# A change to a kernel

A Trainium2 kernel in raw Bass. Each change is traced through the code before it is run; then its result is given, and at the end why.

## The inputs

From the reference program:

~~~python
D_MODEL = 1024
BATCH = 1
SEQ = 256
DEPTH = 2
DEC_BATCH = 8
DEC_SEQ = 1
PAST_LEN = 256
PAGE_SIZE = 128
D_POOL = D_MODEL // 2
POOL_WINDOWS = (2, 4, 8, 16)
POOL_GROUP = D_POOL // len(POOL_WINDOWS)
POOL_HIST = max(POOL_WINDOWS) - 1
D_CONV = D_MODEL // 2
CONV_WIDTH = 3
HEAD_DIM = 64
N_HEADS = D_MODEL // HEAD_DIM
N_KV = 4
GROUP = N_HEADS // N_KV
D_ATTN = N_HEADS * HEAD_DIM
D_KV = N_KV * HEAD_DIM
ROT_DIM = HEAD_DIM // 4
ROPE_THETA = 500000.0
CMP_LEN = 32
CMP_STRIDE = 16
SEL_LEN = 64
N_SEL = 8
WINDOW = 512
Q_BLOCK = 64
FORCE_SCORE = 1.0e4
LN_EPS = 1e-5
ALPHA = (2 * DEPTH) ** 0.25
BETA = (8 * DEPTH) ** -0.25
IN_SIZES = (D_POOL, D_POOL,
            D_CONV, D_CONV, D_CONV, D_CONV,
            D_ATTN, D_KV, D_KV, D_KV, D_KV, D_KV, D_KV, 3 * N_HEADS, D_ATTN,
            3 * D_MODEL)
D_IN = sum(IN_SIZES)
kernel_name = 'nsa_pool_conv_gated_hybrid_step'
~~~

The reference program's inputs, by name, type and shape:

~~~text
x_prompt: float32 [1, 256, 1024]
x_sample: float32 [8, 1, 1024]
cache_k_cmp: float32 [2, 20, 128, 4, 64]
cache_v_cmp: float32 [2, 20, 128, 4, 64]
cache_k_sel: float32 [2, 20, 128, 4, 64]
cache_v_sel: float32 [2, 20, 128, 4, 64]
page_table: int32 [8, 2]
state_k_win: float32 [2, 8, 256, 4, 64]
state_v_win: float32 [2, 8, 256, 4, 64]
state_pool: float32 [2, 8, 15, 512]
state_conv: float32 [2, 8, 2, 512]
w_in: float32 [2, 1024, 9776]
pool_w: float32 [2, 4, 128, 128]
pool_scale: float32 [2, 512]
conv_w: float32 [2, 3, 512]
cmp_pe: float32 [2, 2, 32, 64]
cmp_w: float32 [2, 2, 2048, 64]
proj_a: float32 [2, 512, 1024]
proj_b: float32 [2, 512, 1024]
proj_c: float32 [2, 1024, 1024]
w_out: float32 [2, 1024, 1024]
ln_g: float32 [2, 1024]
ln_b: float32 [2, 1024]
~~~

## The kernel

This version passes the check below. Parts that the changes do not touch are left out, as marked.

~~~python
from contextlib import ExitStack
import numpy as np
import concourse.bass as bass
from concourse import mybir
F32 = mybir.dt.float32
F32R = mybir.dt.float32r
BF16 = mybir.dt.bfloat16
I32 = mybir.dt.int32
ALU = mybir.AluOpType
ACT = mybir.ActivationFunctionType
AX_X = mybir.AxisListType.X
P = 128
DEPTH = 2
D_MODEL = 1024
SEQ = 256
NB = 8
T = SEQ + NB
PAST = 256
KEYS = PAST + 1
HD = 64
HEADS = 16
PAIRS = HEADS // 2
GP = 2
R = 4
CT = 16
TAPS = 32
CMP_CACHED = NB * 2 * 4 * P // 2
CMP_OWN = 2 * 4 * SEQ // 2
NC = 15
KT8 = D_MODEL // P
ALPHA = (2 * DEPTH) ** 0.25
EPS = 1e-5
QK = HD ** -0.5
MASKED = -1.0e30
FLOOR = -1.0e29
WINDOWS = (2, 4, 8, 16)
HIST = 15
KC, VC, KS, KW, VS, VW, Q, NG = 0, 2, 4, 6, 8, 10, 12, 20
PU, CB, CC, CX, PZ, CZ, AZ = 21, 25, 29, 33, 37, 41, 45
KEPT = 53
LATE = 38
Y_A_HI, Y_B_HI, Y_C_HI, M_HI = VS, CZ, KC, AZ
LATE_PV = 46
ROPED = [KS, KS + 1, KW, KW + 1] + list(range(Q, Q + 8))
ROPE_PAIRS = [KS, KW] + list(range(Q, Q + 8, 2))
ROPE_AFTER = [8, 10, 16, 17, 19, 20]
RING = 5
WARM = 11
PRM = {}
# ... lines 50 to 53 left out
    _at += _n
N_PRM = _at
CST = {}
_at = 0
for _name, _n in (("rope_c", T), ("rope_s", T), ("cmp_c", CT), ("cmp_s", CT), ("ident", P), ("perm", P),
                  ("causal", P), ("cmp_mask", 2 * CT), ("own_row", NB), ("own_head", 4 * P),
                  ("inv_count", 4 * CT), ("gate_head", HEADS), ("gate_type", 3),
                  ("own_pick", GP * 2 * HD)):
    CST[_name] = (_at, _n)
    _at += _n
N_CST = _at
ST_PP, ST_PS, ST_CP, ST_CS, N_ST = 0, 60, 540, 548, 612
def make_order(l):
    order = []
    for n in range(21):
        order.append(("dense", n))
        if l and n in (2, 3):
            order.append(("pre_out", n - 2))
        if n in ROPE_AFTER:
            order.append(("rope", ROPE_AFTER.index(n)))
        if n in (9, 10):
            order.append(("cmp_swap", n - 9))
        if n == 13:
            order += [("v_rows", 0), ("v_rows", 1)]
        if n == 15:
            order.append(("v_new_in", 0))
        if n == 18:
            order.append(("v_new", 0))
    order += [("cmp_k", 0), ("gates", 0), ("cmp_v", 0), ("cmp_sum", 0), ("cmp_sum", 1), ("dense", 21),
              ("cmp_rope", 0), ("cmp_vrows", 0), ("dense", 22), ("cmp_scores", 0), ("dense", 23), ("cmp_soft", 0),
              ("dense", 24)]
    nxt = 25
    for p in range(PAIRS):
        order.append(("scores", p))
        if p == 0:
            order.append(("cmp_turn", 0))
        for g2 in range(2):
            u = 2 * p + g2
            if p > 0:
                order.append(("turn", u - 2))
            order.append(("exp", u))
            if g2:
                order.append(("scale", u - 1))
            order.append(("dense", nxt))
            nxt += 1
            if g2 and p > 0:
                order.append(("pv", p - 1))
            if g2:
                order.append(("scale", u))
            if u in POOL_AFTER:
                order.append(("pool", POOL_AFTER.index(u)))
    order += [("turn", HEADS - 2), ("one_cmp_scores", 0), ("one_scores", 0), ("dense", 41), ("turn", HEADS - 1),
              ("dense", 42), ("pv", PAIRS - 1), ("one_turn", 0), ("conv", 0), ("dense", 43), ("one_pv", 0), ("conv", 1),
              ("dense", 44), ("conv", 2), ("dense", 45), ("one_scores", 1), ("dense", 46), ("one_turn", 1),
              ("one_cmp_turn", 0), ("conv", 3), ("dense", 47), ("one_pv", 1), ("silu", 0), ("mix", 0),
              ("dense", 48), ("one_out", 0), ("silu", 1), ("mix", 1), ("dense", 49), ("conv", 4), ("mix", 2),
              ("dense", 50), ("y", 0), ("mix", 3), ("dense", 51), ("y_high", 0), ("y", 2),
              ("dense", 52), ("y_high", 1), ("y_rest", 0), ("y_high", 2)]
    for n in range(3 * GATE_RING):
        order.append(("gate", n))
        order += [[("y_rest", 1), ("y_rest", 2), ("y", 3)], [("y_high", 3)], [("y_rest", 3), ("y", 4)],
                  [("y_high", 4)], [("y_rest", 4), ("y", 5)], [("y_high", 5)], [("y_rest", 5)], [], []][n]
    for i in range(KT8):
        if i >= GATE_RING:
            order += [("gate", 3 * i + j) for j in range(3)]
        order.append(("merge", i))
    for i in range(KT8):
        order.append(("out", i))
        if i:
            order.append(("mean", i - 1))
    if l == DEPTH - 1:
        return order + [("mean", KT8 - 1), ("warm", 0), ("squares", 0), ("norm", 0)]
    order += [("pre_k", 0), ("mean", KT8 - 1), ("pre_k", 1), ("pre_k", 2), ("squares", 0)]
    order += [("pre_k", t) for t in range(3, KT8)] + [("pre_v", t) for t in range(KT8)]
    return order + [("norm", 0)]
POOL_AFTER = (1, 3, 4, 6, 7, 9, 10, 12)
GATE_RING = 3
Y_PARTS = [(CB, Y_B_HI, 4), (PU, Y_A_HI, 4)] + [(Q + 2 * n, Y_C_HI + 2 * n, 2) for n in range(4)]
ORDERS = [make_order(l) for l in range(DEPTH)]
STEPS = [(l, step, i) for l in range(DEPTH) for step, i in ORDERS[l]]
_silu = [s for s in ORDERS[0] if s[0] == "silu" or s[0] == "dense" and s[1] >= AZ]
SIGMOIDS, SIGMOIDS_BEFORE = len(_silu), {s: n + 1 for n, s in enumerate(_silu)}
SLOTS_OF_STEP = {"dense": 1, "cmp_k": 1, "cmp_v": 1, "gate": 1, "merge": 2, "out": 1, "pre_k": 1, "pre_v": 1}
COMPRESS = ("cmp_k", "cmp_v", "pre_k", "pre_v")
SLOT_OF, SLOTS, SPLIT_SLOTS = {}, 0, []
for _l, _step, _i in STEPS:
    if _step in SLOTS_OF_STEP and not (_step in ("pre_k", "pre_v") and _i):
        SLOT_OF[_l, _step, _i] = SLOTS
        if _step not in COMPRESS:
            SPLIT_SLOTS += range(SLOTS, SLOTS + SLOTS_OF_STEP[_step])
        SLOTS += SLOTS_OF_STEP[_step]
SPLIT_NO = {n: d for d, n in enumerate(SPLIT_SLOTS)}
SPLITS = len(SPLIT_SLOTS)
HI_RING = 3
D0, D1, SA, SB, PT0, PT1, OT, MI = range(8)
def banks_of(l, step, i):
    if step in ("pre_k", "pre_v"):
        return [] if i else [(PT0, PT1)[step == "pre_v"]]
    if l and step in ("cmp_k", "cmp_v"):
        return [(SB, PT0)[step == "cmp_v"]]
    if step == "dense":
        return [i % 2]
    if step == "gate":
        return [(KEPT + i) % 2]
    if step == "merge":
        return [SA, SB, PT0] if i % 2 == 0 else [PT1, OT, MI]
    if step == "out":
        return [(KEPT + 3 * KT8 + i) % 2]
# ... lines 162 to 179 left out
    return {"v_new": [SB], "cmp_k": [SA, SB], "gates": [MI],
            "cmp_v": [OT, PT0], "cmp_rope": [MI],
            "cmp_vrows": [SB], "cmp_scores": [SA], "cmp_turn": [PT0], "one_cmp_scores": [SB],
            "one_cmp_turn": [MI], "one_out": [MI]}.get(step, [])
def plan_fills():
    fill, total = {}, [0] * 8
    for l, step, i in STEPS:
        for j, b in enumerate(banks_of(l, step, i)):
            total[b] += 1
            fill[l, step, i, j] = (b, total[b])
    return fill
FILL = plan_fills()
BY_SLOT = set(SLOTS_OF_STEP)
def filled_count(l, step, i, j):
    bank, k = FILL[l, step, i, j]
    return bank, sum(1 for (_, s, _, _), (b, m) in FILL.items() if b == bank and m <= k and s not in BY_SLOT)
def plan_splits():
    split = {}
    for l, step, i in STEPS:
        if (l, step, i) in SLOT_OF and step not in COMPRESS:
            used = [SPLIT_NO[SLOT_OF[l, step, i] + j] for j in range(SLOTS_OF_STEP[step])]
            split[l, step, i] = [d + 2 for d in used if d + 2 < SPLITS]
    for l in range(DEPTH):
        for p in range(PAIRS):
            split[l, "scores", p] = split.pop((l, "dense", 25 + 2 * p))
        split[l, "norm", 0] = split[l, "out", KT8 - 1]
        split[l, "out", KT8 - 1], split[l, "out", KT8 - 2] = split[l, "out", KT8 - 2], []
    return split
SPLIT_AT = plan_splits()
SWAP_AFTER = {SLOT_OF[l, "dense", n + 1]: (l, n) for l in range(DEPTH) for n in [KC, VC] + ROPE_PAIRS}
PARAMS_AT = {SLOT_OF[l, "dense", RING]: l for l in range(DEPTH)}
ROPE_Z = [0, 2, 0, 2, 4, 6]
VECTOR_STEPS = 95
def trunk(nc, x_in, weights, params, consts, pages, kcmp, vcmp, ksel, vsel, kwin, vwin,
          y_out, kv_out, state_out, kwin_out, vwin_out):
    n_pool = kcmp.shape[1]
    with ExitStack() as ctx:
        def sb(name, shape, dt=F32):
            return ctx.enter_context(nc.sbuf_tensor(name, shape, dt))
        def sem(name):
            return ctx.enter_context(nc.semaphore(name))
        bank = [ctx.enter_context(nc.psum_tensor(f"bank{b}", [P, 512], F32)) for b in range(8)]
        def shared(name, shape, at, dt=F32R):
            return nc.alloc_sbuf_tensor_at(name, shape, dt, offset=at)
        x_hi = sb("x_hi", [P, KT8, T], F32R)
# ... lines 225 to 243 left out
        ones = sb("ones", [P, P])
        eps = sb("eps", [P, 1])
# ... lines 246 to 254 left out
        vc_one = sb("vc_one", [P, GP, P])
        bias = sb("bias", [P, 2])
        tmp = sb("tmp", [P, 3, 288])
        c_max = sb("c_max", [P, 32])
        c_sum = sb("c_sum", [P, 32])
# ... lines 260 to 264 left out
        p_cmp = sb("p_cmp", [P, CT])
        p_cmp_x = sb("p_cmp_x", [P, NB, CT])
        p_tail = sb("p_tail", [P, 2, NB])
        one_max = sb("one_max", [P, 3])
        one_sum = sb("one_sum", [P, 3])
        p_cmp_t = sb("p_cmp_t", [P, P])
        p_tail_t = sb("p_tail_t", [2 * NB, P])
        pu_one = sb("pu_one", [P, 4, NB, HIST + 1])
        pu_sum = sb("pu_sum", [P, 4, NB])
        hc_one = sb("hc_one", [P, 4, 3, NB])
        state = sb("state", [P, N_ST])
        rstd = sb("rstd", [P, T])
        NE = HIST + SEQ
        hf = h[:, LATE:KEPT, :].rearrange("p a t -> p (a t)")
        sum_a = hf[:, 0:4 * NE].rearrange("p (g t) -> p g t", g=4)
        sum_b = hf[:, 4 * NE:8 * NE].rearrange("p (g t) -> p g t", g=4)
        pc_t = hf[:, 8 * NE:8 * NE + GP * SEQ].rearrange("p (g t) -> p g t", g=GP)
        vc_at = 8 * NE + GP * SEQ
        vc_bd = hf[:, vc_at:vc_at + GP * R * P].rearrange("p (g r n) -> p g r n", g=GP, r=R)
        halves = hf[:, 0:2 * 10 * 4 * CT].rearrange("p (v s g c) -> p v s g c", v=2, s=10, g=4)
        zf = z[:, :, :].rearrange("p a t -> p (a t)")
        mf = m[:, :, :].rearrange("p a t -> p (a t)")
        q_pad = zf[:, 0:NB * GP * 32].rearrange("p (b g n) -> p b g n", b=NB, g=GP)
        pu_ext = mf[:, 0:4 * NE].rearrange("p (g t) -> p g t", g=4)
        hc_ext = mf[:, 0:4 * (2 + SEQ)].rearrange("p (g t) -> p g t", g=4)
# ... lines 290 to 301 left out
        def c(name):
            at, n = CST[name]
            return cst[:, at:at + n]
        def pr(name, i=0, n=None):
            at, size = PRM[name]
            return prm[:, at + i:at + i + (size if n is None else n)]
# ... lines 308 to 325 left out
        vector_step = sem("vector_step")
# ... lines 327 to 336 left out
        max_ready, probs_ready = sem("max_ready"), sem("probs_ready")
        early_odd = sem("early_odd_scores")
        q_pad_clear, q_pad_ready = sem("q_pad_clear"), sem("q_pad_ready")
        k_new_ready = sem("k_new_ready")
        one_max_ready, one_exped, one_probs = sem("one_max_ready"), sem("one_exped"), sem("one_probs")
        sel_v_used = sem("sel_v_used")
        sigmoids = sem("sigmoids")
        pooled, convolved = sem("pooled"), sem("convolved")
        y_ready = sem("y_ready")
        y_hi_ready, y_split = sem("y_hi_ready"), sem("y_split")
        m_hi_ready, m_split = sem("m_hi_ready"), sem("m_split")
        merged, squared, std_ready = sem("merged"), sem("squared"), sem("std_ready")
        mean_ready, squared_sum, centered = sem("mean_ready"), sem("squared_sum"), sem("centered")
        state_ready, state_staged = sem("state_ready"), sem("state_staged")
        pool_goes = sem("pool_goes")
        kv_stored, state_stored, win_copied, y_stored = (
            sem("kv_stored"), sem("state_stored"), sem("win_copied"), sem("y_stored"))
        block = ctx.enter_context(nc.Block())
        def wait_slot(eng, l, step, i, j=None):
            s = SLOT_OF[l, step, i] + (SLOTS_OF_STEP[step] - 1 if j is None else j)
            eng.wait_ge(slots_done, RING + s + 1)
        def wait_filled(eng, l, step, i, j=0):
            b, k = filled_count(l, step, i, j)
            eng.wait_ge(filled[b], k)
        def wait_emptied(eng, l, step, i, j=0):
            b, k = FILL[l, step, i, j]
            eng.wait_ge(emptied[b], k)
        @block.sync
        def _(sp):
            def load(row, i):
                return sp.dma_start(ring[:, i % RING, :, :], weights[row].rearrange("a p (k n) -> (a p) k n", k=KT8)
                                    ).then_inc(landed[i % RING], 16)
            def swap(l, first):
                for n in (first, first + 1):
                    wait_emptied(sp, l, "dense", n)
                if first in ROPE_PAIRS:
                    u = ROPE_PAIRS.index(first)
                    if u == 0:
                        sp.wait_ge(z_clear, 1)
                    if 2 <= u < 4:
                        sp.wait_ge(roped, l * len(ROPED) + 2 * (u - 1))
                    if u >= 4:
                        sp.wait_ge(cmp_in_ready, 2 * l + u - 3)
                    dst = ROPE_Z[u]
                    for at in (0, 8, HD, HD + 8):
                        to = at + 8 if at % HD == 0 else at - 8
                        sp.dma_start(z[to:to + 8, dst:dst + 2, :], h[at:at + 8, first:first + 2, :]
                                     ).then_inc(rope_landed[u], 16)
                else:
                    if first == KC:
                        sp.wait_ge(z_clear, 1)
                    dst = 4 if first == KC else 6
                    for at in (0, HD):
                        sp.dma_start(z[HD - at:2 * HD - at, dst:dst + 2, 0:SEQ], h[at:at + HD, first:first + 2, 0:SEQ]
                                     ).then_inc(own_landed[first // VC], 16)
            load(slice(0, 1), 0)
            for k in range(KT8 // 2):
                part = slice(2 * k, 2 * k + 2)
                sp.dma_start(m[:, part, :], x_in[:, part, :]).then_inc(x_loaded[k], 16)
            load(slice(1, 2), 1)
            for n in range(2, SLOTS):
                before = n - RING
                if before >= 0:
                    sp.wait_ge(slots_done, RING + before + 1)
                load(slice(n, n + 1), n)
                if before in SWAP_AFTER:
                    swap(*SWAP_AFTER[before])
                if n in PARAMS_AT:
                    l = PARAMS_AT[n]
                    sp.wait_ge(x_ready, (l + 1) * (KT8 // 2))
                    sp.dma_start(prm[:, :], params[l]).then_inc(params_loaded, 16)
            for k in range(KT8 // 2):
                part = slice(2 * k, 2 * k + 2)
                sp.wait_ge(output_ready, k + 1)
                sp.dma_start(y_out[:, part, :], m[:, part, :]).then_inc(y_stored, 16)
            sp.wait_ge(y_stored, KT8 // 2 * 16)
        @block.gpsimd
        def _(pool):
            pool.dma_start(page[:, :], pages).then_inc(pages_loaded, 16)
            pool.memset(ones[:, :], 1.0 / D_MODEL).then_inc(ones_ready, 1)
            pool.memset(eps[:, :], EPS)
            pool.memset(zf, 0.0).then_inc(z_clear, 1)
# ... lines 419 to 430 left out
            def load_pages(l, cache, dst_of, landed_sem):
                with pool.Fori(0, NB) as b:
                    for half in range(2):
                        pg = pool.value_load(page[0:1, bass.ds(b * 2 + half, 1)], min_val=0, max_val=n_pool - 1)
                        pool.dma_start(dst_of(b, half), cache[bass.ds(l, 1), bass.ds(pg, 1)].rearrange(
                            "a b p n -> (a b p) n" if len(cache.shape) == 4 else "a b p g n -> (a b p) g n")
                            ).then_inc(landed_sem, 16)
            def cmp_dst(view):
                return lambda b, half: view[:, bass.ds(b * 2 + half, 1), :].rearrange("p s t -> p (s t)")
            def go():
                pool.sem_inc(pool_goes, 1)
# ... lines 442 to 499 left out
        def _(pe):
            pe.sem_inc(slots_done, RING)
            def keep_warm(times, columns):
                for n in range(times):
                    pe.matmul(bank[OT][:, 0:columns], ones[:, :], c("rope_c")[:, 0:columns] if columns > P else ones[:, :],
                              start=True, stop=True)
            pe.wait_ge(ones_ready, 1)
            keep_warm(WARM, P)
            for l in range(DEPTH):
                def weight(i):
                    s = i % RING
                    pe.wait_ge(landed[s], (i // RING + 1) * 16)
                    return ring[:, s]
                def split_weight_at(i):
                    d = SPLIT_NO[i]
                    pe.wait_ge(w_lo_ready, d + 1)
                    return w_hi[:, d % HI_RING], w_lo[:, i % RING]
                def out_bank(step, i, j=0):
                    b, k = FILL[l, step, i, j]
                    if k > 1:
                        pe.wait_ge(emptied[b], k - 1)
                    return bank[b]
                def done(ins, step, i, j=0):
                    b, _ = FILL[l, step, i, j]
                    ins.then_inc(filled[b], 1)
                def product(out, w, rhs, k0=0, kn=KT8, ready=None):
                    w_high, w_rest = w
                    for k in range(kn):
                        if ready:
                            ready(k)
                        high, rest = rhs(k)
                        pe.matmul(out, w_high[:, k0 + k, :], high, start=(k == 0), stop=False)
                        pe.matmul(out, w_rest[:, k0 + k, :], high, start=False, stop=False)
                        ins = pe.matmul(out, w_high[:, k0 + k, :], rest, start=False, stop=(k == kn - 1))
                    return ins
                def own_scores(out, n, keys):
                    for q in range(2):
                        for gp in range(GP):
                            for b4 in range(4):
                                b = 4 * q + b4
                                ins = pe.matmul(out[32 * b4:32 * b4 + 32, 0:n], q_pad[:, b, gp, :], keys(b, gp),
                                                start=(q == 0 and gp == 0), stop=(q == 1 and gp == 1),
                                                skip_group_check=True)
                    return ins
                def cached_tap(out, w, which, tap):
                    return pe.matmul(out[:, 0:CMP_CACHED // KT8].rearrange("p (n m) -> p n m", m=32), w[:, tap, :],
                                     tap_view[which][:, tap], start=(tap == 0), stop=(tap == KT8 - 1))
                def x_tile(k):
                    return x_hi[:, k, :], x_lo[:, k, :]
                for step, i in ORDERS[l]:
# ... lines 550 to 627 left out
                    elif step == "cmp_sum":
# ... lines 629 to 631 left out
                        if l:
                            wait_emptied(pe, l - 1, "pre_v" if i else "pre_k", 0)
                        for half in range(2):
                            for g2 in range(2):
# ... lines 636 to 677 left out
                        def late_scores(g2, br):
                            rows = slice(g2 * HD, g2 * HD + HD)
                            pe.matmul(late[g2][:, br * 2 * P:(br + 1) * 2 * P], h[rows, tile, P:2 * P],
                                      h[rows, (KS, KW)[br] + gp, 0:2 * P], start=(br == 0), stop=False,
                                      skip_group_check=True)
                        def early_scores(g2):
                            rows = slice(g2 * HD, g2 * HD + HD)
                            return pe.matmul(early[:, g2 * 2 * P:(g2 + 1) * 2 * P].rearrange("p (a n) -> p a n", a=2),
                                             h[rows, tile, 0:P], h[rows, KS + gp:KW + gp + 1:KW - KS, 0:P],
                                             start=(g2 == 1), stop=False, skip_group_check=True)
                        def masked(bank_, parts, j):
                            done(pe.matmul(parts, ident_b[:, :],
                                           causal_b[:, :].unsqueeze(1).to_broadcast([P, parts.shape[1], P]),
                                           start=False, stop=True, skip_group_check=True), step, i, j)
# ... lines 692 to 813 left out
                    elif step == "out":
                        def merge_tile(k):
                            return h_r[:, M_HI + k, :], m_lo[:, k, :]
# ... lines 817 to 819 left out
                        elif i == 0:
                            outs = [out_bank(step, n)[:, 0:T] for n in range(2)]
                            ws = []
                            for ks in (range(0, KT8 - 1), range(KT8 - 1, KT8)):
                                for n in range(2):
                                    if n == len(ws):
                                        ws.append(split_weight_at(SLOT_OF[l, step, n]))
                                    for k in ks:
                                        if n == 0:
                                            pe.wait_ge(m_split, l * KT8 + k + 1)
                                        high, rest = merge_tile(k)
                                        w_high, w_rest = ws[n]
                                        pe.matmul(outs[n], w_high[:, k, :], high, start=(k == 0), stop=False)
                                        pe.matmul(outs[n], w_rest[:, k, :], high, start=False, stop=False)
                                        ins = pe.matmul(outs[n], w_high[:, k, :], rest, start=False,
                                                        stop=(k == KT8 - 1))
                                    if k == KT8 - 1:
                                        ins.then_inc(slots_done, 1)
                    elif step == "mean":
                        wait_emptied(pe, l, "out", i)
                        ins = pe.matmul(bank[SA][:, 0:T], ones[:, :], z[:, i, :], start=(i == 0), stop=(i == KT8 - 1))
                        if i == KT8 - 1:
                            ins.then_inc(mean_ready, 1)
                    elif step == "warm":
                        keep_warm(4, T)
                    elif step == "squares":
                        for k in range(KT8):
                            if k % 2 == 0:
                                pe.wait_ge(squared, l * 4 + k // 2 + 1)
                            ins = pe.matmul(bank[SB][:, 0:T], ones[:, :], m[:, k, :], start=(k == 0),
                                            stop=(k == KT8 - 1))
                        ins.then_inc(squared_sum, 1)
        @block.scalar
        def _(act):
            def round_weight(slot, d):
                act.activation(w_hi[:, d % HI_RING], ring[:, slot % RING], ACT.Copy).then_inc(w_hi_ready, 1)
            act.wait_ge(landed[0], 16)
            round_weight(0, 0)
            for k in range(KT8 // 2):
                act.wait_ge(x_loaded[k], 16)
                act.activation(x_hi[:, 2 * k:2 * k + 2, :], m[:, 2 * k:2 * k + 2, :], ACT.Copy
                               ).then_inc(x_hi_ready, 1)
            act.wait_ge(landed[1], 16)
            round_weight(1, 1)
            for l in range(DEPTH):
                def emptied_by(ins, step, i, j=0):
                    ins.then_inc(emptied[FILL[l, step, i, j][0]], 1)
                def cached_out(layer, step, which):
                    b = FILL[layer, step, 0, 0][0]
                    src = bank[b][:, :].rearrange("p (b t g n) -> p t b g n", b=NB, t=2, g=4)
                    for t in range(2):
                        ins = act.activation(halves[:, which, 0:NB, :, 8 * t:8 * t + 8], src[:, t], ACT.Copy)
                    ins.then_inc(emptied[b], 1)
                def round_next(step, i, which=None):
                    for n, d in enumerate(SPLIT_AT.get((l, step, i), [])):
                        if which is not None and n != which:
                            continue
                        slot = SPLIT_SLOTS[d]
                        act.wait_ge(landed[slot % RING], (slot // RING + 1) * 16)
                        if d >= HI_RING:
                            act.wait_ge(slots_done, RING + SPLIT_SLOTS[d - HI_RING] + 1)
                        round_weight(slot, d)
                for step, i in ORDERS[l]:
                    if step != "norm":
                        round_next(step, i)
                    if step == "dense":
# ... lines 886 to 891 left out
                        if i >= AZ:
                            act.activation(h[:, i, :], src, ACT.Sigmoid).then_inc(sigmoids, 1)
                        else:
                            if i == NG:
# ... lines 896 to 903 left out
                    elif step == "pre_out":
                        wait_slot(act, l - 1, "pre_v" if i else "pre_k", 0)
                        cached_out(l - 1, "pre_v" if i else "pre_k", i)
                    elif step in ("cmp_k", "cmp_v"):
# ... lines 908 to 947 left out
                    elif step == "one_cmp_scores":
                        act.wait_ge(one_max_ready, 3 * l + 1)
                        act.activation(p_cmp[:, 0:NC], bank[SB][:, 0:NC], ACT.Exp, bias=one_max[:, 2:3],
                                       accum_out=one_sum[:, 2:3]).then_inc(emptied[SB], 1)
                    elif step == "one_scores":
                        act.wait_ge(one_max_ready, 3 * l + 2 + i)
                        emptied_by(act.activation(p_one[:, i, :], bank[(SA, PT0)[i]][:, 0:KEYS], ACT.Exp,
                                                  bias=one_max[:, i:i + 1],
                                                  accum_out=one_sum[:, i:i + 1]), step, i)
                    elif step == "one_turn":
                        wait_filled(act, l, step, i)
                        emptied_by(act.activation(p_one_t[:, i, :], bank[(PT1, SB)[i]][:, 0:2 * P], ACT.Copy), step, i)
                    elif step == "one_pv" and i == 1:
                        wait_filled(act, l, step, i)
                        emptied_by(act.activation(o_one, bank[OT][:, :], ACT.Copy), step, i)
                    elif step == "silu":
                        wait_filled(act, l, "one_scores", 1)
# ... lines 965 to 968 left out
                    elif step == "y_high":
                        src, dst, tiles = Y_PARTS[i]
                        act.wait_ge(y_ready, len(Y_PARTS) * l + i + 1)
                        if i == 1:
                            act.wait_ge(kv_stored, (l + 1) * 16)
                        act.activation(h_r[:, dst:dst + tiles, :], h[:, src:src + tiles, :], ACT.Copy
                                       ).then_inc(y_hi_ready, 1)
                    elif step == "gate":
                        tile, j = divmod(i, 3)
                        if tile >= GATE_RING:
                            act.wait_ge(merged, l * KT8 + tile - GATE_RING + 1)
                        wait_slot(act, l, step, i)
                        emptied_by(act.activation(g[:, tile % GATE_RING, j, :], bank[FILL[l, step, i, 0][0]][:, 0:T],
                                                  ACT.Sigmoid), step, i)
                    elif step == "merge":
                        act.wait_ge(merged, l * KT8 + i + 1)
                        act.activation(h_r[:, M_HI + i, :], m[:, i, :], ACT.Copy).then_inc(m_hi_ready, 1)
                    elif step == "norm":
                        for k in range(4):
                            act.wait_ge(centered, l * 4 + k + 1)
                            act.activation(m[:, 2 * k:2 * k + 2, :], z[:, 2 * k:2 * k + 2, :], ACT.Square
                                           ).then_inc(squared, 1)
                        act.wait_ge(squared_sum, l + 1)
                        act.activation(rstd[:, :], bank[SB][:, 0:T], ACT.Sqrt, bias=eps[:, :]).then_inc(std_ready, 1)
                        round_next(step, i)
                        for n in range(KT8):
                            if n % 2 == 0:
                                act.wait_ge(scaled, l * 4 + n // 2 + 1)
                            out = m if l == DEPTH - 1 else x_hi
                            ins = act.activation(out[:, n, :], z[:, n, :], ACT.Identity, bias=pr("ln_b", n, 1))
                            if n % 2:
                                ins.then_inc(output_ready if l == DEPTH - 1 else x_hi_ready, 1)
        @block.vector
        def _(dve):
            def rest_of_weight(slot, d):
                dve.tensor_tensor(w_lo[:, slot % RING], ring[:, slot % RING], w_hi[:, d % HI_RING].bitcast(F32),
                                  ALU.subtract).then_inc(w_lo_ready, 1)
            def rest_of_input(k):
                dve.tensor_tensor(x_lo[:, 2 * k:2 * k + 2, :], m[:, 2 * k:2 * k + 2, :],
                                  x_hi[:, 2 * k:2 * k + 2, :].bitcast(F32), ALU.subtract).then_inc(x_ready, 1)
            dve.wait_ge(w_hi_ready, 1)
            rest_of_weight(0, 0)
            for k in range(KT8 // 2):
                dve.wait_ge(x_hi_ready, k + 1)
                rest_of_input(k)
            dve.wait_ge(w_hi_ready, 2)
            rest_of_weight(1, 1)
            for l in range(DEPTH):
                steps = [0]
                def link(ins):
                    steps[0] += 1
                    ins.then_inc(vector_step, 1)
                    dve.wait_ge(vector_step, l * VECTOR_STEPS + steps[0])
                def emptied_by(ins, step, i, j=0):
                    ins.then_inc(emptied[FILL[l, step, i, j][0]], 1)
                    wait_emptied(dve, l, step, i, j)
                def rotate(src, psum, cos, sin, scratch):
                    dve.tensor_tensor(scratch, psum, sin, ALU.mult)
                    return dve.tensor_tensor(src, src, cos, ALU.mult)
                def rest_next(step, i, which=None):
                    for n, d in enumerate(SPLIT_AT.get((l, step, i), [])):
                        if which is not None and n != which:
                            continue
                        dve.wait_ge(w_hi_ready, d + 1)
                        rest_of_weight(SPLIT_SLOTS[d], d)
                for step, i in ORDERS[l]:
                    if step not in ("scores", "merge", "norm"):
                        rest_next(step, i)
                    if step == "dense" and i >= AZ:
                        dve.wait_ge(sigmoids, l * SIGMOIDS + SIGMOIDS_BEFORE[step, i])
                        emptied_by(dve.tensor_tensor(h[:, i, :], h[:, i, :], bank[FILL[l, step, i, 0][0]][:, 0:T],
                                                     ALU.mult), step, i)
                    if step == "cmp_k":
# ... lines 1042 to 1064 left out
                    if step == "rope":
# ... lines 1066 to 1071 left out
                        link(dve.tensor_tensor(tiles, tiles, c("rope_c").unsqueeze(1).to_broadcast([P, 2, T]),
                                               ALU.mult))
                        dve.tensor_tensor(tiles, tiles, swapped, ALU.add).then_inc(roped, 2)
                        dve.wait_ge(roped, l * len(ROPED) + 2 * i + 2)
                    elif step == "v_new_in":
# ... lines 1077 to 1149 left out
                    elif step == "cmp_scores":
# ... lines 1151 to 1162 left out
                        dve.tensor_tensor(cs[:, :, :], cs[:, :, :], c_max[:, :].unsqueeze(2).to_broadcast([P, 32, CT]),
                                          ALU.subtract).then_inc(cmp_shifted, 1)
                        dve.wait_ge(cmp_shifted, l + 1)
                    elif step == "cmp_soft":
# ... lines 1167 to 1177 left out
                    elif step == "scores":
# ... lines 1179 to 1182 left out
                        dve.tensor_reduce(u_max[:, :, 2:4], bank[MI][:, :].rearrange("p (g a n) -> p g a n", g=2, a=2),
                                          AX_X, ALU.max, negate=True).then_inc(max_ready, 1)
                        wait_filled(dve, l, step, i, 1)
                        dve.tensor_reduce(u_max[:, 1, 0:2], bank[SB][:, :].rearrange("p (a n) -> p a n", a=2),
                                          AX_X, ALU.max, negate=True).then_inc(max_ready, 1)
                        dve.wait_ge(max_ready, l * HEADS + 2 * i + 2)
                    elif step == "exp":
# ... lines 1190 to 1346 left out
                    elif step == "y_rest":
                        lo, hi, tiles = Y_PARTS[i]
                        dve.wait_ge(y_hi_ready, len(Y_PARTS) * l + i + 1)
                        dve.tensor_tensor(h_r[:, lo:lo + tiles, :], h[:, lo:lo + tiles, :],
                                          h_r[:, hi:hi + tiles, :].bitcast(F32), ALU.subtract).then_inc(y_split, 1)
                    elif step == "merge":
                        rest_next(step, i, 0)
                        for j in range(3):
                            wait_emptied(dve, l, "gate", 3 * i + j)
                        wait_slot(dve, l, step, i, 0)
                        banks = [bank[FILL[l, step, i, j][0]] for j in range(3)]
                        emptied_by(dve.tensor_tensor(m[:, i, :], g[:, i % GATE_RING, 0, :], banks[0][:, 0:T], ALU.mult),
                                   step, i, 0)
                        emptied_by(dve.tensor_tensor(tmp[:, 0, 0:T], g[:, i % GATE_RING, 1, :], banks[1][:, 0:T], ALU.mult),
                                   step, i, 1)
                        wait_emptied(dve, l, step, i, 0)
                        wait_emptied(dve, l, step, i, 1)
                        link(dve.tensor_tensor(m[:, i, :], m[:, i, :], tmp[:, 0, 0:T], ALU.add))
                        rest_next(step, i, 1)
                        wait_slot(dve, l, step, i, 1)
                        emptied_by(dve.tensor_tensor(tmp[:, 1, 0:T], g[:, i % GATE_RING, 2, :], banks[2][:, 0:T], ALU.mult),
                                   step, i, 2)
                        wait_emptied(dve, l, step, i, 2)
                        dve.tensor_tensor(m[:, i, :], m[:, i, :], tmp[:, 1, 0:T], ALU.add).then_inc(merged, 1)
                        dve.wait_ge(merged, l * KT8 + i + 1)
                        dve.wait_ge(m_hi_ready, l * KT8 + i + 1)
                        dve.tensor_tensor(m_lo[:, i, :], m[:, i, :], h_r[:, M_HI + i, :].bitcast(F32), ALU.subtract
                                          ).then_inc(m_split, 1)
                    elif step == "out":
                        dve.tensor_tensor(z[:, i, :], x_hi[:, i, :].bitcast(F32), x_lo[:, i, :].bitcast(F32),
                                          ALU.add).then_inc(residual, 1)
                        dve.wait_ge(residual, l * KT8 + i + 1)
                        wait_slot(dve, l, step, i)
                        emptied_by(dve.scalar_tensor_tensor(out=z[:, i, :], in0=z[:, i, :], scalar=ALPHA,
                                                            in1=bank[FILL[l, step, i, 0][0]][:, 0:T],
                                                            op0=ALU.mult, op1=ALU.add), step, i)
                    elif step == "norm":
                        dve.wait_ge(mean_ready, l + 1)
                        wait_emptied(dve, l, "out", KT8 - 1)
                        wait_emptied(dve, l, "out", KT8 - 2)
                        for k in range(4):
                            part = z[:, 2 * k:2 * k + 2, :]
                            dve.tensor_tensor(part, part, bank[SA][:, 0:T].unsqueeze(1).to_broadcast([P, 2, T]),
                                              ALU.subtract).then_inc(centered, 1)
                            dve.wait_ge(centered, l * 4 + k + 1)
                        dve.wait_ge(std_ready, l + 1)
                        link(dve.reciprocal(rstd[:, :], rstd[:, :]))
                        dve.wait_ge(state_stored, (l + 1) * 16)
                        for k in range(4):
                            for n in (2 * k, 2 * k + 1):
                                ins = dve.scalar_tensor_tensor(out=z[:, n, :], in0=z[:, n, :],
                                                               scalar=pr("ln_g", n, 1), in1=rstd[:, :],
                                                               op0=ALU.mult, op1=ALU.mult)
                            ins.then_inc(scaled, 1)
                        if l == DEPTH - 1:
                            break
                        dve.wait_ge(scaled, (l + 1) * 4)
                        rest_next(step, i)
                        for k in range(4):
                            dve.wait_ge(x_hi_ready, (l + 1) * 4 + k + 1)
                            for n in (2 * k, 2 * k + 1):
                                ins = dve.scalar_tensor_tensor(out=x_lo[:, n, :], in0=z[:, n, :],
                                                               scalar=pr("ln_b", n, 1),
                                                               in1=x_hi[:, n, :].bitcast(F32),
                                                               op0=ALU.add, op1=ALU.subtract)
                            ins.then_inc(x_ready, 1)
                        dve.wait_ge(x_ready, (l + 2) * 4)
                assert steps[0] == VECTOR_STEPS, f"VECTOR_STEPS is {steps[0]}"
def _constants():
    t = {k: np.zeros((P, n), np.float32) for k, (_, n) in CST.items()}
# ... lines 1417 to 1419 left out
    cpos = (np.arange(NC) * CT + TAPS - 1).astype(np.float32)
    for cos, sin, at in (("rope_c", "rope_s", pos), ("cmp_c", "cmp_s", cpos)):
        ang = (at[None, :] * inv[:, None]).astype(np.float32).astype(np.float64)
        n = len(at)
# ... lines 1424 to 1456 left out
def kernel(**inputs):
# ... lines 1458 to 1460 left out
    D = DEPTH
    def tiles(w):
        _, kk, n = w.shape
        return w.reshape(D, kk // P, P, n // P, P).transpose(0, 3, 2, 1, 4).reshape(D, n // P, P, kk // P * P)
# ... lines 1465 to 1469 left out
    w_in = a["w_in"]
    def part(name, n):
        return w_in[:, :, at[name]:at[name] + n]
    ng = np.zeros((D, D_MODEL, P), np.float32)
    ng[:, :, 0:48] = w_in[:, :, at["ng"] + (head[None, :] * 3 + np.arange(3)[:, None]).reshape(-1)]
    first = tiles(np.concatenate([part("kc", 256), part("vc", 256), part("ks", 256), part("kw", 256),
                                  part("vs", 256), part("vw", 256), w_in[:, :, at["q"] + by_head], ng], axis=2))
# ... lines 1477 to 1490 left out
    def by_part(v, n):
        return v.reshape(D, n, P).transpose(0, 2, 1)
# ... lines 1493 to 1502 left out
    def cache_cols(v):
        return v.reshape(D, pool_n, P, GP, P).transpose(0, 1, 4, 3, 2)
    def cache_chunks(v):
        return v.reshape(D, pool_n, KT8, 2, KT8, 4, HD).transpose(0, 1, 3, 6, 4, 5, 2).reshape(D, pool_n, P, 4 * HD)
# ... lines 1507 to 1518 left out
    for name in arrays:
        arrays[name] = np.ascontiguousarray(arrays[name])
        args.append(nc.dram_tensor(name + "_dram", arrays[name].shape, mybir.dt.from_np(arrays[name].dtype),
                                   kind="ExternalInput").ap())
    for name, shape in outs.items():
        args.append(nc.dram_tensor(name + "_dram", shape, F32, kind="ExternalOutput").ap())
# ... lines 1525 to 1531 left out
    def p_of(v):
        return v[:, 0:SEQ].reshape(D, 1, SEQ, 4, HD)
    def s_of(v):
        return v[:, SEQ:T].reshape(D, NB, 1, 4, HD)
# ... lines 1536 to 1548 left out
~~~

## The check

Each version is built for the chip and then run in the instruction-level simulator with its race detector on. The run must end, and the outputs must be finite and agree with the reference within bounds. A version can fail by a data race, a semaphore race, a deadlock, NaN or inf, wrong values, a read of memory that it has not written, or a refusal by the build. The simulator fills memory that was never written with NaN and refuses most reads of bytes that still belong to an earlier tile. The race detector takes semaphore waits and drains, with what follows from them, as order. Queue order serves between TensorE's matmuls and transposes, except in the row-tile case below; on another engine it does not order a compute instruction's write after an earlier compute instruction's read, whatever the distance. It also counts as data races, when nothing orders them, two engines on one PSUM bank and 32-partition quadrant, reads included; two matmuls from different row tiles of one tiling mode into one bank and quadrant; and two Pool instructions in which different Q7 cores both read or both write the same 16 partitions, the cores being counted from each operand's start partition. A wait on an engine's compute instruction covers its earlier compute instructions. Most reads of SBUF or PSUM bytes last written under another tensor's name are refused, padding included.

## Change 1, to the kernel above

~~~diff
--- before.py
+++ after.py
@@ -63,6 +63,8 @@
     _at += _n
 N_CST = _at
 ST_PP, ST_PS, ST_CP, ST_CS, N_ST = 0, 60, 540, 548, 612
+AFTER_OUT = {1: [("shift", 0)], 3: [("square", 0), ("square", 1)], 4: [("square", 2), ("square", 3)],
+             5: [("square", 4)], 6: [("square", 5)]}
 def make_order(l):
     order = []
     for n in range(21):
@@ -118,13 +120,11 @@
             order += [("gate", 3 * i + j) for j in range(3)]
         order.append(("merge", i))
     for i in range(KT8):
-        order.append(("out", i))
-        if i:
-            order.append(("mean", i - 1))
+        order += [("out", i)] + AFTER_OUT.get(i, [])
     if l == DEPTH - 1:
-        return order + [("mean", KT8 - 1), ("warm", 0), ("squares", 0), ("norm", 0)]
-    order += [("pre_k", 0), ("mean", KT8 - 1), ("pre_k", 1), ("pre_k", 2), ("squares", 0)]
-    order += [("pre_k", t) for t in range(3, KT8)] + [("pre_v", t) for t in range(KT8)]
+        return order + [("mean", 0), ("square", 6), ("square", 7), ("norm", 0)]
+    order += [("pre_k", 0), ("mean", 0), ("pre_k", 1), ("square", 6), ("square", 7)]
+    order += [("pre_k", t) for t in range(2, KT8)] + [("pre_v", t) for t in range(KT8)]
     return order + [("norm", 0)]
 POOL_AFTER = (1, 3, 4, 6, 7, 9, 10, 12)
 GATE_RING = 3
@@ -209,7 +209,7 @@
 SWAP_AFTER = {SLOT_OF[l, "dense", n + 1]: (l, n) for l in range(DEPTH) for n in [KC, VC] + ROPE_PAIRS}
 PARAMS_AT = {SLOT_OF[l, "dense", RING]: l for l in range(DEPTH)}
 ROPE_Z = [0, 2, 0, 2, 4, 6]
-VECTOR_STEPS = 95
+VECTOR_STEPS = 105
 def trunk(nc, x_in, weights, params, consts, pages, kcmp, vcmp, ksel, vsel, kwin, vwin,
           y_out, kv_out, state_out, kwin_out, vwin_out):
     n_pool = kcmp.shape[1]
@@ -274,6 +274,7 @@
         hc_one = sb("hc_one", [P, 4, 3, NB])
         state = sb("state", [P, N_ST])
         rstd = sb("rstd", [P, T])
+        z_shift, z_sum, mean_sq = tmp[:, 0, 0:T], tmp[:, 1, 0:T], tmp[:, 2, 0:T]
         NE = HIST + SEQ
         hf = h[:, LATE:KEPT, :].rearrange("p a t -> p (a t)")
         sum_a = hf[:, 0:4 * NE].rearrange("p (g t) -> p g t", g=4)
@@ -346,7 +347,9 @@
         y_hi_ready, y_split = sem("y_hi_ready"), sem("y_split")
         m_hi_ready, m_split = sem("m_hi_ready"), sem("m_split")
         merged, squared, std_ready = sem("merged"), sem("squared"), sem("std_ready")
-        mean_ready, squared_sum, centered = sem("mean_ready"), sem("squared_sum"), sem("centered")
+        mean_ready, squared_sum = sem("mean_ready"), sem("squared_sum")
+        shift_sum, shift_ready, shifted = sem("shift_sum"), sem("shift_ready"), sem("shifted")
+        z_summed, mean_squared, var_ready = sem("z_summed"), sem("mean_squared"), sem("var_ready")
         state_ready, state_staged = sem("state_ready"), sem("state_staged")
         pool_goes = sem("pool_goes")
         kv_stored, state_stored, win_copied, y_stored = (
@@ -835,20 +838,21 @@
                                                         stop=(k == KT8 - 1))
                                     if k == KT8 - 1:
                                         ins.then_inc(slots_done, 1)
+                    elif step == "shift":
+                        wait_emptied(pe, l, "out", 0)
+                        pe.matmul(bank[SA][:, 0:T], ones[:, :], z[:, 0, :], start=True, stop=True).then_inc(shift_sum, 1)
+                    elif step == "square":
+                        pe.wait_ge(squared, l * KT8 + i + 1)
+                        ins = pe.matmul(bank[SB][:, 0:T], ones[:, :], h[:, i, :], start=(i == 0), stop=(i == KT8 - 1))
+                        if i == KT8 - 1:
+                            ins.then_inc(squared_sum, 1)
                     elif step == "mean":
-                        wait_emptied(pe, l, "out", i)
-                        ins = pe.matmul(bank[SA][:, 0:T], ones[:, :], z[:, i, :], start=(i == 0), stop=(i == KT8 - 1))
-                        if i == KT8 - 1:
-                            ins.then_inc(mean_ready, 1)
-                    elif step == "warm":
-                        keep_warm(4, T)
-                    elif step == "squares":
-                        for k in range(KT8):
-                            if k % 2 == 0:
-                                pe.wait_ge(squared, l * 4 + k // 2 + 1)
-                            ins = pe.matmul(bank[SB][:, 0:T], ones[:, :], m[:, k, :], start=(k == 0),
-                                            stop=(k == KT8 - 1))
-                        ins.then_inc(squared_sum, 1)
+                        pe.wait_ge(shift_ready, l + 1)
+                        pe.wait_ge(z_summed, l * (KT8 - 2) + KT8 - 2)
+                        pe.matmul(bank[SA][:, 0:T], ones[:, :], z_sum, start=True, stop=False)
+                        wait_emptied(pe, l, "out", KT8 - 1)
+                        pe.matmul(bank[SA][:, 0:T], ones[:, :], z[:, KT8 - 1, :], start=False, stop=True
+                                  ).then_inc(mean_ready, 1)
         @block.scalar
         def _(act):
             def round_weight(slot, d):
@@ -983,13 +987,20 @@
                     elif step == "merge":
                         act.wait_ge(merged, l * KT8 + i + 1)
                         act.activation(h_r[:, M_HI + i, :], m[:, i, :], ACT.Copy).then_inc(m_hi_ready, 1)
+                    elif step == "shift":
+                        act.wait_ge(shift_sum, l + 1)
+                        act.activation(z_shift, bank[SA][:, 0:T], ACT.Copy, scale=float(KT8)).then_inc(shift_ready, 1)
+                    elif step == "square":
+                        if i < 2:
+                            act.wait_ge(shifted, l + 1)
+                        else:
+                            wait_emptied(act, l, "out", i)
+                        act.activation(h[:, i, :], z[:, i, :], ACT.Square).then_inc(squared, 1)
                     elif step == "norm":
-                        for k in range(4):
-                            act.wait_ge(centered, l * 4 + k + 1)
-                            act.activation(m[:, 2 * k:2 * k + 2, :], z[:, 2 * k:2 * k + 2, :], ACT.Square
-                                           ).then_inc(squared, 1)
-                        act.wait_ge(squared_sum, l + 1)
-                        act.activation(rstd[:, :], bank[SB][:, 0:T], ACT.Sqrt, bias=eps[:, :]).then_inc(std_ready, 1)
+                        act.wait_ge(mean_ready, l + 1)
+                        act.activation(mean_sq, bank[SA][:, 0:T], ACT.Square).then_inc(mean_squared, 1)
+                        act.wait_ge(var_ready, l + 1)
+                        act.activation(rstd[:, :], rstd[:, :], ACT.Sqrt, bias=eps[:, :]).then_inc(std_ready, 1)
                         round_next(step, i)
                         for n in range(KT8):
                             if n % 2 == 0:
@@ -1022,9 +1033,9 @@
                 def emptied_by(ins, step, i, j=0):
                     ins.then_inc(emptied[FILL[l, step, i, j][0]], 1)
                     wait_emptied(dve, l, step, i, j)
-                def rotate(src, psum, cos, sin, scratch):
-                    dve.tensor_tensor(scratch, psum, sin, ALU.mult)
-                    return dve.tensor_tensor(src, src, cos, ALU.mult)
+                def sum_up(first, i):
+                    dve.tensor_tensor(z_sum, first, z[:, i, :], ALU.add).then_inc(z_summed, 1)
+                    dve.wait_ge(z_summed, l * (KT8 - 2) + i)
                 def rest_next(step, i, which=None):
                     for n, d in enumerate(SPLIT_AT.get((l, step, i), [])):
                         if which is not None and n != which:
@@ -1376,19 +1387,36 @@
                         dve.tensor_tensor(z[:, i, :], x_hi[:, i, :].bitcast(F32), x_lo[:, i, :].bitcast(F32),
                                           ALU.add).then_inc(residual, 1)
                         dve.wait_ge(residual, l * KT8 + i + 1)
-                        wait_slot(dve, l, step, i)
-                        emptied_by(dve.scalar_tensor_tensor(out=z[:, i, :], in0=z[:, i, :], scalar=ALPHA,
-                                                            in1=bank[FILL[l, step, i, 0][0]][:, 0:T],
-                                                            op0=ALU.mult, op1=ALU.add), step, i)
+                        if i == 2:
+                            dve.wait_ge(shift_ready, l + 1)
+                            dve.tensor_tensor(z[:, 0:2, :], z[:, 0:2, :], z_shift.unsqueeze(1).to_broadcast([P, 2, T]),
+                                              ALU.subtract).then_inc(shifted, 1)
+                            dve.wait_ge(shifted, l + 1)
+                            sum_up(z[:, 0, :], 1)
+                        psum = bank[FILL[l, step, i, 0][0]][:, 0:T]
+                        if i < 2:
+                            wait_slot(dve, l, step, i)
+                            emptied_by(dve.scalar_tensor_tensor(out=z[:, i, :], in0=z[:, i, :], scalar=ALPHA, in1=psum,
+                                                                op0=ALU.mult, op1=ALU.add), step, i)
+                        else:
+                            link(dve.scalar_tensor_tensor(out=z[:, i, :], in0=z[:, i, :], scalar=ALPHA, in1=z_shift,
+                                                          op0=ALU.mult, op1=ALU.subtract))
+                            wait_slot(dve, l, step, i)
+                            emptied_by(dve.tensor_tensor(z[:, i, :], z[:, i, :], psum, ALU.add), step, i)
+                            if i < KT8 - 1:
+                                sum_up(z_sum, i)
                     elif step == "norm":
                         dve.wait_ge(mean_ready, l + 1)
-                        wait_emptied(dve, l, "out", KT8 - 1)
-                        wait_emptied(dve, l, "out", KT8 - 2)
                         for k in range(4):
+                            if k == 1:
+                                dve.wait_ge(mean_squared, l + 1)
+                                dve.wait_ge(squared_sum, l + 1)
+                                dve.tensor_tensor(rstd[:, :], bank[SB][:, 0:T], mean_sq, ALU.subtract
+                                                  ).then_inc(var_ready, 1)
+                                dve.wait_ge(var_ready, l + 1)
                             part = z[:, 2 * k:2 * k + 2, :]
-                            dve.tensor_tensor(part, part, bank[SA][:, 0:T].unsqueeze(1).to_broadcast([P, 2, T]),
-                                              ALU.subtract).then_inc(centered, 1)
-                            dve.wait_ge(centered, l * 4 + k + 1)
+                            link(dve.tensor_tensor(part, part, bank[SA][:, 0:T].unsqueeze(1).to_broadcast([P, 2, T]),
+                                                   ALU.subtract))
                         dve.wait_ge(std_ready, l + 1)
                         link(dve.reciprocal(rstd[:, :], rstd[:, :]))
                         dve.wait_ge(state_stored, (l + 1) * 16)
~~~

### Trace

1. Hunks in order.
 - `AFTER_OUT` table: adds one "shift" after out 1, and squares 0 to 5 after outs 3 to 6.
 - `make_order`: "mean" runs once, "warm" and "squares" go, and squares 6 and 7 follow the mean.
 - `VECTOR_STEPS` goes from 95 to 105.
 - `z_shift, z_sum, mean_sq` become views of `tmp[:, 0..2, 0:T]`.
 - Semaphores: `centered` goes; `shift_sum`, `shift_ready`, `shifted`, `z_summed`, `mean_squared`, `var_ready` come.
 - PE: shift writes bank SA, squares write bank SB from `h[:, i, :]`, mean writes SA with two matmuls.
 - ACT: shift reads SA, square writes `h` 0 to 7, norm reads SA into `mean_sq`, then takes Sqrt of `rstd` in place.
 - DVE: `rotate` is replaced by `sum_up`; out gains a shift and a running sum; norm takes the variance from SB and links its subtractions.

2. Order and deadlock on the shift. PE runs out 0 and 1 together, then `wait_emptied(pe, l, "out", 0)`, which the DVE step out 0 meets without needing the shift. The matmul increments `shift_sum`; ACT, after its rounding for outs 0 and 1, writes `z_shift` and increments `shift_ready`; DVE waits for that only at out 2. PE goes on to out 2, whose bank needs out 0 emptied. No cycle there.

3. Order of the squares. PE square 0 follows out 3 and waits `squared >= l*8 + 1`. ACT reaches square 0 after `round_next("out", 3)`, whose landed weights and finished slots lie behind PE. ACT then waits `shifted`, incremented in DVE's out 2. Squares 2 to 7 wait for their own out emptied. Square 5 follows out 6, and out 5 needs nothing later. No cycle.

4. Counts. `sum_up(z[:, 0, :], 1)` waits `l*6 + 1`; then i = 2 to 6 wait `l*6 + 2` to `l*6 + 6`. PE's mean waits `l*6 + 6`, so it agrees. `squared` rises 8 per layer. New links: outs 2 to 7 give six and the norm subtractions give four, so 95 + 10 = 105, which agrees with `VECTOR_STEPS`. The removed `rotate` has no use in the printed lines; the uses in left-out lines cannot be checked.

5. Are `tmp` bytes free when ACT writes `z_shift`? The last merge, i = 7, reads `tmp` 0 under `link` and `tmp` 1 with an increment of `merged` that DVE itself waits on. Out 0 comes after both on DVE, and its `emptied` reaches PE and then ACT through `shift_sum`. `z_sum` is first written by DVE at out 2, after those waits. PE reads it in the mean, and DVE's next-layer use lies behind `mean_ready`. All are written under the name `tmp`, so no foreign name is read.

6. Are `h` tiles 0 to 7 free for the squares? `Y_C_HI = KC` puts the rounded y parts there, read by PE up to the merges. ACT's square 0 waits `shifted`, from DVE after every `wait_slot` of the merges, so those PE reads are complete. The key and value stores are behind `kv_stored`, which ACT waited for at y_high 1. PE reads `h` under the same name ACT wrote; `h` is F32, as its pairing with `h_r` shows. In layer 1, dense 0 can write tile 0 only after its slot is done, which covers PE's square matmuls.

7. Bank contents before reuse. Merge 6 uses SA, SB and PT0; DVE emptied them before out 0, so shift on SA and square 0 on SB start on free banks. The mean restarts SA with `start=True` after `shift_ready`, so ACT's read of the shift is finished. `start` with `stop` on the pair of mean matmuls forms one group; SB holds the square group alone. Groups do not share a bank.

8. Does DVE overwrite z before ACT has squared it? Norm k = 0 writes z 0 and 1 after `mean_ready`. PE passed squares 0 to 5 before the mean, each with its wait on `squared`, so ACT's reads of tiles 0 to 5 are over. From k = 1 DVE also waits `squared_sum`, which covers tiles 6 and 7. PE's reads of z 0 and z 7 lie before `mean_ready`. This closes.

9. Arithmetic. `ones` holds 1/1024, so a sum over 128 rows scaled by `float(KT8)` is the mean of tile 0. Tiles 0 and 1 lose it after the fact, the others in `ALPHA*x - z_shift + psum`. The variance is the mean of squares minus `mean_sq`, both of shifted values, then Sqrt with `bias=eps`. The formula holds.

10. SA in the norm, engine by engine. ACT: `act.wait_ge(mean_ready, l + 1)`, then `act.activation(mean_sq, bank[SA][:, 0:T], ACT.Square).then_inc(mean_squared, 1)`. DVE: `dve.wait_ge(mean_ready, l + 1)`, then in the loop at k = 0 the branch `if k == 1` is skipped, and the subtraction reads `bank[SA][:, 0:T].unsqueeze(1)...` at once. `dve.wait_ge(mean_squared, l + 1)` stands first at k = 1. Does anything order the k = 0 read against ACT's read? ACT waits for `mean_ready` from PE, not for the subtraction; the next thing ACT needs from DVE is `var_ready`, after its SA read. DVE's k = 0 needs nothing that follows ACT's Square. ACT's squares 6 and 7 come before that Square, and DVE's k = 0 does not wait for them either. So nothing orders them.

11. Does a pair of reads count? Both cover 128 partitions of SA, hence all four quadrants. The Trainium skill's PSUM page says that ScalarE and VectorE reading one bank and quadrant together raise a collision, read against read included, with wrong data for the readers. The check counts the same pair as a data race. In the old code only DVE read SA here, while ACT took its Sqrt from SB.

12. The other trips. At k = 1 to 3 DVE has waited `mean_squared`, so those SA reads follow ACT's. DVE's SB read follows `squared_sum`, and ACT no longer reads SB in the norm. ACT's in-place Sqrt on `rstd` follows `var_ready`, and the reciprocal follows `std_ready`. Only k = 0 is exposed, in layer 0 first.

13. Weighing. Deadlock, counts, values and buffer reuse close in the printed lines. The unordered ACT and DVE reads of bank SA at the start of the norm exist on every schedule, since no wait chain links them. The forecast is a data race on a PSUM bank, met in layer 0's norm.

Verdict before the run: it fails with a data race (chance of passing: 4 in 100).

### Result

The version failed with a data race.

~~~text
PsumBankConflict: PSUM bank conflict (core 0): Activation READ(bank2) and the earlier DVE READ(bank2) both use PSUM bank 2, partitions 0-31, and nothing orders them: the earlier instruction is DVE instruction #504 and engine Activation is only synchronized with DVE instructions through #503.
Prior Instruction I-10263 : DVE TensorTensor wait:S[mean_ready]>=1 out=[dt.float32@z_set:[[2112, 128], [1, 528]]] in=[dt.float32@z_set:[[2112, 128], [1, 528]], dt.float32@bank2_set:[[512, 128], [0, 2], [1, 264]]] op=AluOpType.subtract  update:S[vector_step]++1
Current Instruction I-8444 : ACT Activation wait:S[mean_ready]>=1 out=[dt.float32@tmp_set+576:[[864, 128], [1, 264]]] in=[dt.float32@bank2_set:[[512, 128], [1, 264]], 0, 1, 0] func=ActivationFunctionType.Square  update:S[mean_squared]++1
~~~

## Trying a fix

Step 10 found this fault. Bank2 is SA: DVE #504, the k = 0 subtraction, waits only for `mean_ready` >= 1, as does ACT's Square into `mean_sq`; ACT knows DVE only through #503. The `mean_squared` wait has to stand before the loop, not at k == 1.

~~~diff
--- before.py
+++ after.py
@@ -1408,7 +1408,7 @@
                     elif step == "norm":
                         dve.wait_ge(mean_ready, l + 1)
+                        dve.wait_ge(mean_squared, l + 1)
                         for k in range(4):
                             if k == 1:
-                                dve.wait_ge(mean_squared, l + 1)
                                 dve.wait_ge(squared_sum, l + 1)
                                 dve.tensor_tensor(rstd[:, :], bank[SB][:, 0:T], mean_sq, ALU.subtract
~~~

All four subtractions now follow ACT's read of SA. ACT's Square needs only `mean_ready` and earlier steps, all fed by DVE's finished outs, so the earlier wait closes no cycle. No link is added, and `VECTOR_STEPS` stays 105. The bank reuse and the tiles of `z`, `tmp` and `h` are ordered in the printed lines. What remains is a second fault that rests on left-out lines or lies after this point. Chance of passing: 87 in 100.

The patched version passed the check.

The run passes, so the wait on `mean_squared` before the loop cures the fault; the patched version was not run on a chip. It gives up the overlap of DVE's k = 0 subtraction with ACT's Square of SA, and that subtraction now also follows ACT's squares 6 and 7, which stand earlier on ACT. The forecast's remaining risk, resting on left-out lines, did not show in this check. The wait did not have to be this one: ACT's Square waiting for the k = 0 subtraction would order that pair as well. That the tiles of `tmp` and `h` are ordered in the printed lines was also too much to say: any earlier use of `tmp[:, 2, 0:T]` and the stores behind `kv_stored` stand in left-out lines.

## Why change 1 failed

The deciding rule comes from the check: two engines on one PSUM bank and quadrant race where nothing orders their accesses, even when both only read, and a shared wait on the producer orders neither reader against the other. Before the change only DVE read SA in the norm, and ACT took its Sqrt from SB. By the Trainium skill's PSUM page, a chip raises a collision error when two such reads overlap, and the readers mostly get wrong data (not run).

The trace in hindsight. The trace's forecast was right: step 10 set ACT's `mean_ready` wait beside DVE's unguarded k = 0 read, and step 11 supplied the rule for two reads. The count in step 4, 95 + 6 + 4 = 105, holds, as do the `z_summed` values. Step 4 left `rotate` open and step 6 took the dtype of `h` from its pairing with `h_r`; both rested on left-out lines. Step 5 did not trace when the third view, `mean_sq`, is free. The patched version leaves all of these unchanged and passes, so the simulator check settles them there. The message confirms step 13's layer 0.

To carry over. When a change puts a second engine on a PSUM bank and quadrant that another engine uses, check that waits order every pair of their accesses, reads included and on the first loop trip too: a shared wait on the producer orders neither against the other.
